# A change to a kernel

A Trainium2 kernel in Tile for eight cores. Each change is traced through the code before it is run; then its result is given, and at the end why.

## The inputs

From the reference program:

~~~python
D_MODEL = 1024
BATCH = 1
SEQ = 512
DEPTH = 2
CTX_LEN = 256
GRID_W = 64
MIX_W = D_MODEL
N_GROUPS = 4
GROUP_W = MIX_W // N_GROUPS
IN_W = 8 * GROUP_W
NA_HEADS = 4
NA_HEAD_DIM = GROUP_W // NA_HEADS
NA_ROWS = 8
NA_COLS = 16
CONV_K = 3
FOURIER_HEADS = 4
FOURIER_DIM = GROUP_W // FOURIER_HEADS
S5_CH = 16
S5_GROUPS = GROUP_W // S5_CH
S5_STATE = 64
PEER_HEADS = 8
PEER_KEYS = 128
PEER_EXPERTS = PEER_KEYS * PEER_KEYS
PEER_TOPK = 16
PEER_QDIM = 256
PEER_HALF = PEER_QDIM // 2
PEER_CHUNK = 128
N_MOD = 6
EPS = 1e-6
NEG = -1e30
kernel_name = "hybrid_natten_conv_fnet_s5_peer_dit"
_drawn_inputs = setup_float32
def setup_float32(seed: int = 0) -> dict:
    key = jax.random.key(0)
    ks = iter(jax.random.split(key, 40))
    f32 = jnp.float32
    def nrm(shape, s):
        return jax.random.normal(next(ks), shape, f32) * s
    D = D_MODEL
    n_idx = jnp.arange(S5_STATE, dtype=f32)
    return {
        "x": nrm((BATCH, SEQ, D), 1.0),
        "c": nrm((BATCH, D), 1.0),
        "ctx": nrm((BATCH, CTX_LEN, D), 1.0),
        "c_ctx": nrm((D,), 1.0),
        "ada_w": nrm((DEPTH, D, N_MOD * D), 0.5 * D ** -0.5),
        "ada_b": nrm((DEPTH, N_MOD * D), 0.02),
        "norm1_g": 1.0 + nrm((DEPTH, D), 0.02),
        "norm2_g": 1.0 + nrm((DEPTH, D), 0.02),
        "w_in": nrm((DEPTH, D, IN_W), D ** -0.5),
        "na_rpb": nrm((DEPTH, NA_HEADS, 2 * NA_ROWS - 1, 2 * NA_COLS - 1), 0.02),
        "conv_w": nrm((DEPTH, CONV_K, GROUP_W), CONV_K ** -0.5),
        "s5_a_re": -0.5 + nrm((DEPTH, 2, S5_GROUPS, S5_STATE), 0.01),
        "s5_a_im": math.pi * n_idx + nrm((DEPTH, 2, S5_GROUPS, S5_STATE), 0.01),
        "s5_b_re": nrm((DEPTH, 2, S5_GROUPS, S5_STATE, S5_CH), (2.0 * S5_CH) ** -0.5),
        "s5_b_im": nrm((DEPTH, 2, S5_GROUPS, S5_STATE, S5_CH), (2.0 * S5_CH) ** -0.5),
        "s5_c_re": nrm((DEPTH, 2, S5_GROUPS, S5_CH, S5_STATE), (2.0 * S5_STATE) ** -0.5),
        "s5_c_im": nrm((DEPTH, 2, S5_GROUPS, S5_CH, S5_STATE), (2.0 * S5_STATE) ** -0.5),
        "s5_log_dt": jax.random.uniform(next(ks), (DEPTH, 2, S5_GROUPS), f32,
                                        minval=math.log(1e-3), maxval=math.log(1e-1)),
        "s5_d": nrm((DEPTH, GROUP_W), 1.0),
        "s5_w_glu": nrm((DEPTH, GROUP_W, GROUP_W), GROUP_W ** -0.5),
        "grp_g": 1.0 + nrm((DEPTH, N_GROUPS, GROUP_W), 0.02),
        "w_out": nrm((DEPTH, MIX_W, D), MIX_W ** -0.5),
        "peer_wq": nrm((DEPTH, D, PEER_HEADS * PEER_QDIM), D ** -0.5),
        "peer_keys": nrm((DEPTH, PEER_HEADS, 2, PEER_KEYS, PEER_HALF), PEER_HALF ** -0.5),
        "peer_u": nrm((DEPTH, PEER_EXPERTS, D), D ** -0.5),
        "peer_v": nrm((DEPTH, PEER_EXPERTS, D), 1.0),
        "final_g": 1.0 + nrm((D,), 0.02),
    }
def setup_float32(seed=0):
    import zlib
    import numpy as np
    out = dict(_drawn_inputs(seed))
    spreads = {}
    factors = {}
    for name, (base, spread) in spreads.items():
        noise = np.random.default_rng([zlib.crc32(name.encode()), seed]).standard_normal(out[name].shape)
        drawn = base * np.exp(spread * noise) if base else spread * noise
        out[name] = __import__('jax').numpy.asarray(drawn.astype(out[name].dtype))
    for name, factor in factors.items():
        out[name] = (out[name] * factor).astype(out[name].dtype)
    return out
def setup_inputs():
    return {k: jnp.asarray(v).astype(jnp.bfloat16) for k, v in setup_float32(0).items()}
~~~

## The kernel

This version passes the check below. Parts that the changes do not touch are left out, as marked.

~~~python
import numpy as np
import ml_dtypes
import concourse.bass as bass
from concourse import mybir
BF = mybir.dt.bfloat16
F32 = mybir.dt.float32
FH = mybir.dt.float16
I32 = mybir.dt.int32
AF = mybir.ActivationFunctionType
OP = mybir.AluOpType
AX = mybir.AxisListType
GROUPS = [list(range(8))]
EPS = 1e-6
SEGS = [(0, 1, 16, 0), (1, 2, 8, 16), (2, 4, 5, 24), (4, 8, 3, 34), (8, 16, 1, 46)]
NCAND = 54
def input_shard_spec():
    ax = ("core_a", "core_b", "hbm")
    return {
        "ada_w": (None, None, ax),
        "ada_b": (None, ax),
        "peer_u": (None, ax, None),
        "peer_v": (None, ax, None),
    }
def _bf(a):
    return np.ascontiguousarray(a).astype(ml_dtypes.bfloat16)
def _consts():
    f8 = np.float64
# ... lines 28 to 81 left out
    io = np.broadcast_to(np.arange(128, dtype=np.int32)[None, :], (128, 128))
    return dict(cb128=_bf(cb128), sel=_bf(sel.reshape(32, 2048)), cs64=cs64.astype(np.float16), hc=hc.astype(np.float16),
                fc=np.ascontiguousarray(fc), gsel=_bf(gsel), io=np.ascontiguousarray(io).astype(np.int32))
def kernel(tc, ins, outs):
    with (
        tc.sbuf_pool(name="pers", bufs=1) as pers,
        tc.sbuf_pool(name="wts", bufs=1) as wts,
        tc.psum_pool(name="psum", bufs=1) as psum,
        tc.tile_pool(name="dram", bufs=1, space=bass.MemoryType.DRAM) as dpool,
    ):
        K(tc, ins, outs, pers, wts, psum, dpool).run()
class K:
    def __init__(self, tc, ins, outs, pers, wts, psum, dpool):
        self.tc, self.nc, self.ins, self.outs = tc, tc.nc, ins, outs
        self.pers, self.wts, self.psum, self.dpool = pers, wts, psum, dpool
    def mm2(self, shape=(128, 2, 512), dt=F32):
        return self.psum.tile(list(shape), dt, name="mm2", tag="mm2", bufs=2)
    def sm(self, shape, dt=F32):
        return self.psum.tile(list(shape), dt, name="sm", tag="sm", bufs=4)
    def bc(self, outt, inn, stream=None, **kw):
        red = "reduce" in kw
        with self.tc.collective(replica_groups=GROUPS, shared_outs=[outt], shared_ins=[inn] if red else [],
                                sems=1, stream=stream) as cc:
            (recv,) = cc.sems
            inc = cc.remote_dma_broadcast_einops(outt, inn, remote_sem=recv, **kw)
            cc.wait_inc(recv, inc, acquire=[outt], acquire_for_writing=[inn] if red else [])
    def fill(self, engs="av"):
        for e in engs:
            if self.fillers:
                self.fillers.pop(0)(self.nc.scalar.copy if e == "a" else self.nc.vector.tensor_copy)
    def gate(self, ap):
        self.ngate = getattr(self, "ngate", 0) + 1
        d = self.dpool.tile([1, ap.shape[-1]], ap.dtype, name=f"gate{self.ngate}")
        self.nc.sync.dma_start(out=d[:], in_=ap)
    def run(self):
        nc, ins, pers = self.nc, self.ins, self.pers
        self.pid = nc.partition_id()
        self.half = self.pid % 2
        self.hd = self.pid // 2
        E = mybir.EngineType
        eng = {E.PE, E.DVE, E.Activation, E.SP}
        self.fillers = []
        with self.tc.sbuf_pool(name="ph_a", bufs=1) as ph:
            with self.tc.manual_schedule(engines=eng):
                self.mods = [None, None]
                self.s5 = [None, None]
                self.bias = [None, None]
                self.win, self.wglu, self.diag = [None, None], [None, None], [None, None]
                self.load_consts(ph)
                self.prep0(ph)
                self.small_dma(0)
                self.ada(ph, 0)
                self.layer0_norm(ph)
                h2 = self.merge(ph, 0)
        with self.tc.sbuf_pool(name="ph_b", bufs=1) as ph:
            with self.tc.manual_schedule(engines=eng):
                self.peer(ph, 0, h2)
                self.next_norm(ph)
        with self.tc.sbuf_pool(name="ph_c", bufs=1) as ph:
            with self.tc.manual_schedule(engines=eng):
                self.gate(self.hT[0:1, 0, 0, 0:2])
                self.fill("avavav")
                self.load_wq_a(1)
                self.front(ph, 1)
                h2 = self.merge(ph, 1)
        with self.tc.sbuf_pool(name="ph_d", bufs=1) as ph:
            with self.tc.manual_schedule(engines=eng):
                self.peer(ph, 1, h2)
                self.final(ph)
    def load_consts(self, ph):
        nc, ins, pers, pid = self.nc, self.ins, self.pers, self.pid
        cst = _consts()
        dr = {k: nc.inline_tensor(v, name="c_" + k) for k, v in cst.items()}
        vrA = ph.tile([44, 128], BF, name="vrA")
        vrB = ph.tile([56, 128], BF, name="vrB")
        nc.vector.memset(vrB[:], 0.0)
        self.xt = []
        for i in range(6):
            t = self.wts.tile([128, 1024], BF, name="UT", tag="UT", bufs=21)
            src = ins["x"][0, 128 * i:128 * i + 128, :] if i < 4 else ins["ctx"][0, 128 * (i - 4):128 * (i - 4) + 128, :]
            self.xt.append((t, src))
        nc.sync.dma_start(out=vrA[0:8, :], in_=ins["c"][0, :].rearrange("(a b) -> a b", b=128))
        nc.sync.dma_start(out=vrA[8:16, :], in_=ins["c_ctx"][:].rearrange("(a b) -> a b", b=128))
        cb = pers.tile([128, 1024], BF, name="cb")
        nc.sync.dma_start(out=cb[:], in_=dr["cb128"][:, :])
        for i in range(2):
            nc.sync.dma_start(out=self.xt[i][0][:], in_=self.xt[i][1])
        nc.sync.dma_start(out=vrA[16:32, :], in_=ins["norm1_g"][:, :].rearrange("l (a b) -> (l a) b", b=128))
        nc.sync.dma_start(out=vrA[32:44, :], in_=ins["ada_b"][:, :].rearrange("l (a b) -> (l a) b", b=128))
        for i in range(2, 6):
# ... lines 172 to 181 left out
        idh = pers.tile([128, 128], FH, name="identh")
        nc.vector.tensor_copy(idh[:], self.ident)
        self.identh = idh[:]
        self.ones = pers.tile([128, 128], BF, name="ones")
        nc.vector.memset(self.ones[:], 1.0)
        self.epst = pers.tile([128, 1], F32, name="epst")
        nc.vector.memset(self.epst[:], EPS)
        pv = self.sm([128, 44], BF)
        nc.tensor.transpose(pv[:], vrA[:], self.ident[0:44, 0:44])
        self.vec = pers.tile([128, 100], F32, name="vec")
        nc.vector.tensor_copy(self.vec[:, 0:44], pv[:])
        def rows(lo, n, ap):
            nc.gpsimd.dma_start(out=vrB[lo - 44:lo - 44 + n, 0:ap.shape[-1]], in_=ap)
        fcst = pers.tile([128, 132], F32, name="fcst")
        gs = pers.tile([2, 128], BF, name="gsel")
        ld = pers.tile([2, 4], BF, name="ldt")
        rows(84, 4, ins["s5_a_re"][:, :, bass.ds(pid * 2, 2), :].rearrange("l d g p -> (l d) (g p)"))
        rows(88, 4, ins["s5_a_im"][:, :, bass.ds(pid * 2, 2), :].rearrange("l d g p -> (l d) (g p)"))
        with nc.allow_non_contiguous_dma("tiny"):
            nc.gpsimd.dma_start(out=ld[:], in_=ins["s5_log_dt"][:, :, bass.ds(pid * 2, 2)].rearrange("l d g -> g (l d)"))
        nc.gpsimd.dma_start(out=fcst[:], in_=dr["fc"][:, :])
        nc.gpsimd.dma_start(out=gs[:], in_=dr["gsel"][:, :])
        rows(44, 16, ins["norm2_g"][:, :].rearrange("l (a b) -> (l a) b", b=128))
        rows(60, 8, ins["final_g"][:].rearrange("(a b) -> a b", b=128))
# ... lines 206 to 208 left out
        crow = ph.tile([128, 128], BF, name="crow")
        for ri, nm in enumerate(("s5_c_re", "s5_c_im")):
            for li in range(2):
                for d in range(2):
                    lo = 64 * ri + 32 * li + 16 * d
                    (nc.gpsimd if li == 0 else nc.sync).dma_start(
                        out=crow[lo:lo + 16, :].rearrange("h (g p) -> h g p", g=2),
                        in_=ins[nm][li, d, bass.ds(pid * 2, 2), :, :].rearrange("g h p -> h g p"))
        self.brow = pers.tile([128, 2, 2, 2, 16], BF, name="brow")
        for ri, nm in enumerate(("s5_b_re", "s5_b_im")):
            nc.gpsimd.dma_start(out=self.brow[:, ri, :, :, :].rearrange("p l d h -> p (l d) h"),
                                in_=ins[nm][:, :, bass.ds(pid * 2, 2), :, :].rearrange("l d g p h -> (g p) (l d) h"))
        self.sel = pers.tile([32, 2, 8, 128], BF, name="sel")
        nc.sync.dma_start(out=self.sel[:].rearrange("p g s c -> p (g s c)"), in_=dr["sel"][:, :])
        self.cs64 = pers.tile([128, 128], FH, name="cs64")
        nc.sync.dma_start(out=self.cs64[:], in_=dr["cs64"][:, :])
        hcst = pers.tile([128, 2624], FH, name="hcst")
# ... lines 226 to 228 left out
        wmb = pers.tile([128, 64], BF, name="wmb")
        self.wm = wmb[:]
        nc.gpsimd.tensor_scalar(wmb[:], hcst[:, 2560:2624], 1.0e30, None, OP.mult)
        self.io = pers.tile([128, 128], I32, name="io")
        nc.sync.dma_start(out=self.io[:], in_=dr["io"][:, :])
# ... lines 234 to 236 left out
        self.itj = pers.tile([128, 128, 12], BF, name="itj")
        nc.gpsimd.iota(self.itj[:], [[1, 128], [0, 12]], base=0, channel_multiplier=0,
                       allow_small_or_imprecise_dtypes=True)
    def consts_b(self):
        nc, pers = self.nc, self.pers
        vrB, gs, ld, crow = self.cb_
        pv = self.sm([128, 56], BF)
        nc.tensor.transpose(pv[:], vrB[:], self.ident[0:56, 0:56])
        nc.vector.tensor_copy(self.vec[:, 44:100], pv[:])
        pl = self.sm([128, 4])
        nc.tensor.matmul(pl[:], lhsT=gs[:], rhs=ld[:], start=True, stop=True)
        self.dt = pers.tile([128, 4], F32, name="dt")
        nc.scalar.activation(self.dt[:], pl[:], AF.Exp)
        pc = self.sm([128, 128], BF)
        nc.tensor.transpose(pc[:], crow[:], self.ident)
        self.cvec = pers.tile([128, 2, 2, 2, 16], F32, name="cvec")
        nc.vector.tensor_copy(self.cvec[:].rearrange("p a b c d -> p (a b c d)"), pc[:])
    def load_ada(self, ph, li):
        ws = []
        for q in range(3):
            w = ph.tile([128, 8, 256], BF, name="adaw", tag="adaw", bufs=3)
            self.nc.sync.dma_start(
                out=w[:], in_=self.ins["ada_w"][li, :, 256 * q:256 * q + 256].rearrange("(k p) c -> p k c", p=128))
            ws.append(w)
        self.adaw[li] = ws
    def prep0(self, ph):
        nc, ins, pid = self.nc, self.ins, self.pid
        own = ph.tile([128, 1024], BF, name="own")
        nc.sync.dma_start(out=own[0:64, :], in_=ins["x"][0, bass.ds(pid * 64, 64), :])
        nc.sync.dma_start(out=own[64:96, :], in_=ins["ctx"][0, bass.ds(pid * 32, 32), :])
        self.xT = self.pers.tile([128, 8, 96], F32, name="xT")
        self.own = own
        self.ss0 = ph.tile([128, 6], F32, name="ss0")
        junk = self.wts.tile([128, 1024], BF, name="UT", tag="UT", bufs=21)
        for i in range(6):
            nc.scalar.activation(junk[:], self.xt[i][:], AF.Square, accum_out=self.ss0[:, i:i + 1])
        th = ph.tile([128, 16], F32, name="siluth")
        nc.scalar.activation(th[:], self.vec[:, 0:16], AF.Tanh, scale=0.5)
        nc.vector.tensor_scalar(th[:], th[:], 0.5, 0.5, OP.mult, OP.add)
        self.sil = self.pers.tile([128, 8, 2], FH, name="sil")
        nc.vector.tensor_tensor(self.sil[:].rearrange("p k s -> p s k"),
                                th[:].rearrange("p (s k) -> p s k", s=2),
                                self.vec[:, 0:16].rearrange("p (s k) -> p s k", s=2), OP.mult)
    def ring(self):
        return self.wts.tile([128, 8, 256], BF, name="ring", tag="ring", bufs=5)
    def ada(self, ph, li):
        nc, ins, pers = self.nc, self.ins, self.pers
        if li not in self.adaw:
            self.load_ada(ph, li)
        ws = self.adaw[li]
        ps = self.sm([128, 6, 2])
        for j in range(6):
            for k in range(8):
                nc.tensor.matmul(ps[:, j, :], lhsT=ws[j // 2][:, k, (j % 2) * 128:(j % 2) * 128 + 128],
                                 rhs=self.sil[:, k, :], start=(k == 0), stop=(k == 7))
        ms = ph.tile([128, 6, 2], F32, name=f"modsend{li}")
        nc.vector.tensor_tensor(ms[:], ps[:], self.vec[:, 32 + 6 * li:38 + 6 * li][:, :, None].to_broadcast([128, 6, 2]), OP.add)
        ma = pers.tile([128, 8, 6, 2], F32, name=f"modall{li}")
        self.bc(ma[:], ms[:], repeat="R p j s -> S p R j s")
        self.ma = getattr(self, "ma", {})
        self.ma[li] = ma
    def ada_recv(self, li):
        nc, ins, pers, ma = self.nc, self.ins, self.pers, self.ma[li]
        m = ma[:].rearrange("p r j s -> p (r j) s").rearrange("p (m k) s -> p m k s", m=6)
        es1 = pers.tile([128, 8, 2], F32, name=f"es1_{li}")
        es2 = pers.tile([128, 8, 2], F32, name=f"es2_{li}")
        for es, mi, vo in ((es1, 1, 16), (es2, 4, 44)):
            nc.vector.scalar_tensor_tensor(es[:], m[:, mi], 1.0,
                                           self.vec[:, vo + 8 * li:vo + 8 * li + 8][:, :, None].to_broadcast([128, 8, 2]),
                                           OP.add, OP.mult)
        self.mods[li] = dict(sh1=m[:, 0], es1=es1[:], g1=m[:, 2], sh2=m[:, 3], es2=es2[:], g2=m[:, 5])
    def layer0_norm(self, ph):
        nc = self.nc
        ss = self.ss0
        rstd = ph.tile([128, 6], F32, name="rstd0")
        self.tc.keep_in_program_order(nc.scalar.preload_act_table_set("natural_log_exp_and_others"))
        nc.scalar.activation(rstd[:], ss[:], AF.Ln, scale=1.0 / 1024, bias=self.epst[:, 0:1])
        nc.scalar.activation(rstd[:], rstd[:], AF.Exp, scale=-0.5)
        for i in range(6):
            nc.vector.tensor_scalar(self.xt[i][:], self.xt[i][:], rstd[:, i:i + 1], None, OP.mult)
        self.consts_b()
        self.s5tab(ph)
        self.ada_recv(0)
        self.gate(self.mods[0]["es1"][0:1, 0, :])
        self.load_keys(0)
        self.start_uv(0)
        self.load_wo(0)
        self.load_wq_a(0)
        hT = self.wts.tile([128, 8, 8, 96], FH, name="hall", tag="hall", bufs=1)
        self.hT = hT
        md = self.mods[0]
        for k in range(8):
            ps = self.sm([128, 768], BF)
            for i in range(6):
                nc.tensor.transpose(ps[:, 128 * i:128 * i + 128], self.xt[i][:, 128 * k:128 * k + 128], self.ident)
            nc.vector.tensor_scalar(hT[:, :, k, 0:64], ps[:, 0:512].rearrange("p (r t) -> p r t", t=64),
                                    md["es1"][:, k, 0:1], md["sh1"][:, k, 0:1], OP.mult, OP.add)
            nc.scalar.activation(hT[:, :, k, 64:96], ps[:, 512:768].rearrange("p (r t) -> p r t", t=32), AF.Identity,
                                 bias=md["sh1"][:, k, 1:2], scale=md["es1"][:, k, 1:2])
        self.small_post(0)
        self.s5mat_a(ph, 0, nc.vector)
        self.s5mat_b(ph, 0, nc.gpsimd)
        self.s5mm_a(ph, 0)
        self.front(ph, 0)
        ps = self.sm([128, 8, 96], BF)
        for k in range(8):
            nc.tensor.transpose(ps[:, k, :], self.own[0:96, 128 * k:128 * k + 128], self.ident[0:96, 0:96])
        nc.vector.tensor_copy(self.xT[:], ps[:])
    def win_dma(self, li):
        nc, ins, pid, hd = self.nc, self.ins, self.pid, self.hd
        w = self.wts.tile([128, 8, 384], BF, name="win", tag="win", bufs=1)
        wv = ins["w_in"][li, :, :].rearrange("(k p) c -> p k c", p=128)
        for src, n, off in ((pid * 32 + 768, 32, 256), (pid * 32 + 1024, 32, 288), (pid * 32 + 1280, 32, 320),
                            (pid * 32 + 1792, 32, 352), (hd * 64, 64, 0), (hd * 64 + 256, 64, 64),
                            (hd * 64 + 512, 64, 128), (hd * 64 + 1536, 64, 192)):
            nc.sync.dma_start(out=w[:, :, off:off + n], in_=wv[:, :, bass.ds(src, n)])
        self.win[li] = w
    def small_dma(self, li):
        nc, ins, pid, hd = self.nc, self.ins, self.pid, self.hd
        if li == 0:
            self.win_dma(0)
        pz = self.pers.tile([15, 128], BF, name=f"rpbz{li}")
        nc.vector.memset(pz[:], 0.0)
        nc.sync.dma_start(out=pz[:, 48:79], in_=ins["na_rpb"][li, bass.ds(hd, 1), :, :].rearrange("o a b -> (o a) b"))
        pd = self.dpool.tile([16, 128], BF, name=f"rpbd{li}")
        nc.sync.dma_start(out=pd[0:15, :], in_=pz[:])
        g = self.pers.tile([128, 2, 256], BF, name=f"wglu{li}")
        nc.sync.dma_start(out=g[:], in_=ins["s5_w_glu"][li, :, :].rearrange("(k p) c -> p k c", p=128))
        self.wglu[li] = g
        br = []
        for i in range(2):
            b = self.pers.tile([128, 8, 64], BF, name=f"brev{li}_{i}")
            for rr in range(4):
                base = 128 * (7 - 4 * i - rr) + 32
                src = pd[:, :].rearrange("a b -> (a b)")[bass.ds(base - 32 * self.half, 1)]
                src = bass.AP(tensor=src.tensor, offset=src.offset, ap=[[1, 32], [128, 8], [1, 64]])
                nc.sync.dma_start(out=b[32 * rr:32 * rr + 32, :, :], in_=src)
            br.append(b)
        self.bias[li] = br
    def small_post(self, li):
        nc = self.nc
        for i in range(2):
            b = self.bias[li][i]
            nc.gpsimd.tensor_tensor(b[:], self.wm[:, None, :].to_broadcast([128, 8, 64]), b[:], OP.add)
        dg = self.pers.tile([96, 3, 32], BF, name=f"diag{li}")
        for k in range(3):
            nc.vector.tensor_scalar(dg[64:96, k, :], self.ident[0:32, 0:32], self.vec[0:32, 94 + 3 * li + k:95 + 3 * li + k], None, OP.mult)
        self.diag[li] = dg
    def s5tab(self, ph):
        nc, pers = self.nc, self.pers
        V = nc.vector
        are = self.vec[:, 84:88]
        aim = self.vec[:, 88:92]
        dt = self.dt[:]
        uid = [0]
        big = ["t15a", "t15b", "t15c", "t15d", "zt"]
        def T(shape, d=F32, p=ph):
            uid[0] += 1
            if shape[-1] == 96:
                return p.tile(shape, d, name=f"s5t_{uid[0]}", tag=big.pop(0))
            return p.tile(shape, d, name=f"s5t_{uid[0]}")
        lam = T([128, 2, 4])
        V.tensor_tensor(lam[:, 0, :], are, dt, OP.mult)
        V.tensor_tensor(lam[:, 1, :], aim, dt, OP.mult)
        V.tensor_scalar(lam[:, 1, :], lam[:, 1, :], float(1.0 / (2 * np.pi)), None, OP.mult)
        n_ = 18
        sh = [128, 2, 2, n_]
        nt = self.ntab[:, None, :, :].to_broadcast(sh)
        l4 = lambda q: lam[:, q, :].rearrange("p (l d) -> p l d", l=2)[:, :, :, None].to_broadcast(sh)
        mag = T(sh)
        V.tensor_tensor(mag[:], nt, l4(0), OP.mult)
        nc.scalar.activation(mag[:], mag[:], AF.Exp)
        tw = float(2 * np.pi * (1 - 2e-7))
        fl = lambda x: x.rearrange("p a b c -> p (a b c)")
        def turns(turn, shape, pairs):
# ... lines 412 to 434 left out
        t8 = T(s8)
        k8 = T(s8, I32)
        f8 = T(s8)
        V.tensor_copy(k8[:], ph_[:, :, :, 16:17])
        V.tensor_copy(f8[:], k8[:])
        V.tensor_tensor(t8[:], ph_[:, :, :, 16:17], f8[:], OP.subtract)
        s96 = [128, 2, 2, 96]
        phc = T(s96)
        V.tensor_tensor(phc[:], self.ctab[:, None, None, :].to_broadcast(s96), t8[:].to_broadcast(s96), OP.mult)
        cosT = pers.tile(s96, F32, name="cosT")
        sinT = pers.tile(s96, F32, name="sinT")
        turns(phc[:], s96, (cosT[:], sinT[:]))
        V.tensor_tensor(pre[:], pre[:], mag[:], OP.mult)
        V.tensor_tensor(pim[:], pim[:], mag[:], OP.mult)
        dat0 = pers.tile([128, 2, 2, 2, 96], F32, name="dat0")
        for li in range(2):
            V.tensor_copy(dat0[:, li], mag[:, li, :, 16:17][:, :, :, None].to_broadcast([128, 2, 2, 96]))
        V.memset(dat0[:].rearrange("p l d r c -> p (l d r) c")[:, :, 0:1], 0.0)
        s4 = [128, 4]
        den = T(s4)
        tmp = T(s4)
        V.tensor_tensor(den[:], are, are, OP.mult)
        V.tensor_tensor(tmp[:], aim, aim, OP.mult)
        V.tensor_tensor(den[:], den[:], tmp[:], OP.add)
        V.reciprocal(den[:], den[:])
        nr = T(s4)
        v4_ = lambda x: x.rearrange("p l d n -> p (l d) n")
        V.tensor_scalar(nr[:], v4_(pre[:])[:, :, 17], -1.0, None, OP.add)
        wre = T(s4)
        wim = T(s4)
        ni = v4_(pim[:])[:, :, 17]
        V.tensor_tensor(wre[:], nr[:], are, OP.mult)
        V.tensor_tensor(tmp[:], ni, aim, OP.mult)
        V.tensor_tensor(wre[:], wre[:], tmp[:], OP.add)
        V.tensor_tensor(wre[:], wre[:], den[:], OP.mult)
        V.tensor_tensor(wim[:], ni, are, OP.mult)
        V.tensor_tensor(tmp[:], nr[:], aim, OP.mult)
        V.tensor_tensor(wim[:], wim[:], tmp[:], OP.subtract)
        V.tensor_tensor(wim[:], wim[:], den[:], OP.mult)
        s16 = [128, 4, 16]
        bre = self.brow[:, 0].rearrange("p l d h -> p (l d) h")
        bim = self.brow[:, 1].rearrange("p l d h -> p (l d) h")
        bbr = T(s16)
        bbi = T(s16)
        t16 = T(s16)
        wr_, wi_ = wre[:][:, :, None].to_broadcast(s16), wim[:][:, :, None].to_broadcast(s16)
        V.tensor_tensor(bbr[:], bre, wr_, OP.mult)
        V.tensor_tensor(t16[:], bim, wi_, OP.mult)
        V.tensor_tensor(bbr[:], bbr[:], t16[:], OP.subtract)
# ... lines 484 to 487 left out
    def s5mat_a(self, ph, li, E):
        nc, pers, tab = self.nc, self.pers, self.tab
        V = nc.vector
        pre, pim = tab["pre"][:, li], tab["pim"][:, li]
        bbr, bbi = tab["bbr"][:, 2 * li:2 * li + 2, :], tab["bbi"][:, 2 * li:2 * li + 2, :]
        def T(shape, nm, d=F32):
            if li == 0 and nm in ("s5mt", "s5mu"):
                return ph.tile(shape, d, name=nm, tag="pT", bufs=2)
            if li == 0 and nm == "s5mf":
                return ph.tile(shape, d, name=nm, tag="big3", bufs=1)
            nm = {"s5mt": "s5mv", "s5mu": "s5mw"}.get(nm, nm)
            return ph.tile(shape, d, name=nm, tag=nm if nm in ("s5mv", "s5mw", "s5mL", "s5mR") else nm + str(li))
        sh = [128, 2, 8, 16]
        tt = T(sh, "s5mt")
        tt2 = T(sh, "s5mu")
        L = T([128, 2, 2, 8, 16], "s5mL", FH)
        def P(x, lo):
            return x[:, :, lo:lo + 8][:, :, :, None].to_broadcast(sh)
        def B(x):
            return x[:, :, None, :].to_broadcast(sh)
        def comb(out, a, b, c, d, op):
            E.tensor_tensor(tt[:], a, b, OP.mult)
            E.tensor_tensor(tt2[:], c, d, OP.mult)
            E.tensor_tensor(out, tt[:], tt2[:], op)
        comb(L[:, :, 0], P(pre, 0), B(bbr), P(pim, 0), B(bbi), OP.subtract)
        comb(L[:, :, 1], P(pre, 0), B(bbi), P(pim, 0), B(bbr), OP.add)
        self.s5[li] = dict(L=L, cos=tab["cos"][:, li], sin=tab["sin"][:, li], dat0=tab["dat0"][:, li])
    def s5mat_b(self, ph, li, E):
        nc, pers, tab = self.nc, self.pers, self.tab
        V = nc.vector
        pre, pim = tab["pre"][:, li], tab["pim"][:, li]
        bbr, bbi = tab["bbr"][:, 2 * li:2 * li + 2, :], tab["bbi"][:, 2 * li:2 * li + 2, :]
        def T(shape, nm, d=F32):
            if li == 0 and nm in ("s5mv", "s5mw"):
                return ph.tile(shape, d, name=nm, tag="pT", bufs=2)
            if li == 0 and nm == "s5mf":
                return ph.tile(shape, d, name=nm, tag="big3", bufs=1)
            nm = {"s5mt": "s5mv", "s5mu": "s5mw"}.get(nm, nm)
            return ph.tile(shape, d, name=nm, tag=nm if nm in ("s5mv", "s5mw", "s5mL", "s5mR") else nm + str(li))
        sh = [128, 2, 8, 16]
        tt = T(sh, "s5mv")
        tt2 = T(sh, "s5mw")
        Rr = T([128, 2, 2, 8, 16], "s5mR", FH)
        Cs = pers.tile([128, 2, 2, 128], FH, name=f"Cs{li}")
        cre, cim = self.cvec[:, 0, li], self.cvec[:, 1, li]
        def P(x, lo):
            return x[:, :, lo:lo + 8][:, :, :, None].to_broadcast(sh)
        def B(x):
            return x[:, :, None, :].to_broadcast(sh)
        def comb(out, a, b, c, d, op):
            E.tensor_tensor(tt[:], a, b, OP.mult)
            E.tensor_tensor(tt2[:], c, d, OP.mult)
            E.tensor_tensor(out, tt[:], tt2[:], op)
        rf = T([128, 2, 2, 8, 16], "s5mf")
        comb(rf[:, :, 0], P(pre, 8), B(cre), P(pim, 8), B(cim), OP.subtract)
        comb(rf[:, :, 1], P(pre, 8), B(cim), P(pim, 8), B(cre), OP.add)
        E.tensor_copy(Rr[:, :, 0], rf[:, :, 0])
        E.tensor_scalar(Rr[:, :, 1], rf[:, :, 1], -1.0, None, OP.mult)
        a8r = pre[:, :, 16:17][:, :, :, None].to_broadcast(sh)
        a8i = pim[:, :, 16:17][:, :, :, None].to_broadcast(sh)
        cs4 = Cs[:].rearrange("p d r (t h) -> p d r t h", t=8)
        comb(cs4[:, :, 0], rf[:, :, 0], a8r, rf[:, :, 1], a8i, OP.subtract)
        comb(tt[:], rf[:, :, 1], a8r, rf[:, :, 0], a8i, OP.add)
        E.tensor_scalar(cs4[:, :, 1], tt[:], -1.0, None, OP.mult)
        self.s5[li].update(Rr=Rr, Cs=Cs)
    def s5mm_a(self, ph, li):
        nc, pers, s5 = self.nc, self.pers, self.s5[li]
        L = s5["L"]
        LT = pers.tile([128, 2, 2, 128], FH, name=f"LT{li}")
        ps = self.sm([128, 4, 128], FH)
        for q in range(4):
            nc.tensor.transpose(ps[:, q, :], L[:, q // 2, q % 2].rearrange("p s h -> p (s h)"), self.identh)
        nc.vector.tensor_copy(LT[:].rearrange("p d r c -> p (d r c)"), ps[:].rearrange("p q c -> p (q c)"))
        s5["LT"] = LT
    def s5mm_b(self, ph, li):
        nc, pers, s5 = self.nc, self.pers, self.s5[li]
        L, Rr = s5["L"], s5["Rr"]
        M = pers.tile([128, 2, 128], FH, name=f"M{li}")
        ms = ph.tile([128, 2, 2, 128], F32, name="s5ms", tag="s5ms")
# ... lines 567 to 573 left out
        for g in range(2):
            nc.scalar.copy(ms[:, g], pms[g][:])
        nc.gpsimd.tensor_tensor(ms[:], ms[:], self.maskfb[:, None, :, :].to_broadcast([128, 2, 2, 128]), OP.mult)
        nc.gpsimd.tensor_tensor(M[:], ms[:, :, 0, :], ms[:, :, 1, :], OP.add)
        s5["M"] = M
    def front(self, ph, li):
        nc, hT, win, s5 = self.nc, self.hT, self.win[li], self.s5[li]
        full = li == 0
        V, A = nc.vector, nc.scalar
# ... lines 583 to 585 left out
        def proj(lo, m):
            ps = self.mm2()
            for n in range(2):
                for k in range(8):
                    nc.tensor.matmul(ps[0:m, n, 0:384], lhsT=win[:, k, lo:lo + m], rhs=hT[:, 4 * n:4 * n + 4, k, :],
                                     start=(k == 0), stop=(k == 7))
            return ps
        nq = 3 if full else 2
        T = 96 if full else 64
        tA = 48 if full else 32
        sndA = ph.tile([128, 8, tA], FH, name="sndA")
        sndB = ph.tile([64, 8, T], BF, name="sndB")
        z = ph.tile([96, 771], BF, name="zcv")
        nc.gpsimd.memset(z[64:96, :], 0.0)
        H = ph.tile([128, 2, 2, 96], FH, name="s5H")
        nc.gpsimd.memset(H[:, 0, :, 0:1], 0.0)
        nc.gpsimd.memset(H[:, 1, :, 31:32], 0.0)
        ps = proj(256, 128)
        uF = ph.tile([32, 768], FH, name="uF", tag="t15a")
        A.copy(xv(uF[:, 256:768]), v4(ps, 96, 32)[:, :, :, 0:64])
        A.copy(cv(uF[:, 0:256]), v4(ps, 96, 32)[:, :, :, 64:96])
        c0 = ph.tile([32, 768], FH, name="cv0")
        c1 = ph.tile([96, 768], FH, name="cv1")
# ... lines 609 to 620 left out
        Ug = ph.tile([128, 2, 96], FH, name="Ug")
        V.tensor_copy(Ug[:], up[:])
        qs = ph.tile([64, 3, 128], FH, name="qs")
        kT = ph.tile([64, 768], FH, name="kT", tag="t15b")
# ... lines 625 to 637 left out
        b = ph.tile([128, 2, 2, 96], F32, name="s5b")
# ... lines 639 to 643 left out
        def scores(i):
            S = self.mm2((128, 1024))
            if i < 2:
                nc.tensor.matmul(S[:, 0:512], lhsT=qs[:, i, :], rhs=kT[:, 0:512], start=True, stop=False)
                nc.tensor.matmul(S[:, 0:512], lhsT=self.perm, rhs=self.bias[li][i][:].rearrange("p a b -> p (a b)"),
                                 start=False, stop=True)
            nc.tensor.matmul(S[:, 512:768], lhsT=qs[:, i, :], rhs=kT[:, 512:768], start=True, stop=True)
            return S
        def smax(i, S):
            lo = 0 if i < 2 else 512
            mx = ph.tile([128, 4], F32, name="mx", tag="mx", bufs=3)
            V.reduce_max(mx[:, 0:1], S[:, lo:768], axis=AX.X)
            V.tensor_scalar(mx[:, 1:2], mx[:, 0:1], -1.0, None, OP.mult)
            P = ph.tile([128, 768], FH, name="P", tag="P", bufs=2)
            A.activation(P[:, lo:768], S[:, lo:768], AF.Exp, bias=mx[:, 1:2], accum_out=mx[:, 2:3])
            return mx, P
        def pnorm(i, mx, P):
            lo = 0 if i < 2 else 512
            V.reciprocal(mx[:, 3:4], mx[:, 2:3])
            V.tensor_scalar(P[:, lo:768], P[:, lo:768], mx[:, 3:4], None, OP.mult)
            pt = self.sm([128, 6, 128], FH)
            for kt in range(lo // 128, 6):
                nc.tensor.transpose(pt[:, kt, :], P[:, 128 * kt:128 * kt + 128], self.identh)
            return pt
        def pev(i, pt, eng):
            k0 = 0 if i < 2 else 4
            pT = ph.tile([128, 6, 128], FH, name="pT", tag="pT", bufs=2)
            eng(pT[:, k0:6, :], pt[:, k0:6, :])
            return pT
        def pout(i, pT):
            k0 = 0 if i < 2 else 4
            for kt in range(k0, 6):
                nc.tensor.matmul(po[:, i, :], lhsT=vt[:, kt, :], rhs=pT[:, kt, :], start=(kt == k0), stop=(kt == 5))
# ... lines 677 to 684 left out
        vv = ph.tile([128, 2, 2, 96], F32, name="s5v")
        t1, t2, t3, t4 = (ph.tile([128, 2, 96], F32, name=f"s5t{q}") for q in range(4))
# ... lines 687 to 692 left out
        gg = ph.tile([128, 2, 2, 96], F32, name="s5g")
# ... lines 694 to 699 left out
        vF = ph.tile([64, 768], FH, name="vF", tag="t15c")
        A.copy(xv(vF[:, 0:512]), v4(pv, 0, 64)[:, :, :, 0:64])
        A.copy(cv(vF[:, 512:768]), v4(pv, 0, 64)[:, :, :, 64:96])
        zF = ph.tile([128, 768], FH, name="zF", tag="t15d")
# ... lines 704 to 709 left out
        vt = ph.tile([128, 6, 64], FH, name="vt")
# ... lines 711 to 725 left out
        Yg = ph.tile([128, 2, 96], FH, name="Yg")
        yps = []
        for g in range(2):
# ... lines 729 to 731 left out
            for d in range(2):
                for r in range(2):
                    nc.tensor.matmul(yp[:], lhsT=s5["Cs"][sl, d, r, :], rhs=H[sl, d, r, :],
                                     start=False, stop=(d == 1 and r == 1))
            yps.append(yp)
        for g in range(2):
            V.tensor_copy(Yg[:, g, :], yps[g][:])
        yo = ph.tile([32, 768], F32, name="s5y", tag="big3", bufs=1)
# ... lines 740 to 748 left out
        zt = ph.tile([128, 6, 128], FH, name="zt", tag="zt")
# ... lines 750 to 771 left out
        for t in range(4):
            for r in range(2):
                nc.tensor.matmul(fp[:, 0:256], lhsT=zt[:, 2 + t, 64 * r:64 * r + 64], rhs=self.dftx[:, t, r, :],
                                 start=(t == 0 and r == 0), stop=(t == 3 and r == 1))
        if full:
            for t in range(2):
                for r in range(2):
                    nc.tensor.matmul(fp[:, 256:384], lhsT=zt[:, t, 64 * r:64 * r + 64], rhs=self.dftc[:, t, r, :],
                                     start=(t == 0 and r == 0), stop=(t == 1 and r == 1))
        rA = ph.tile([128, 8, tA], FH, name="rA")
        rB = ph.tile([64, 8, T], BF, name="rB")
        self.bc(rB[:], sndB[:], rearrange="R p S t -> S p R t")
        po = self.sm([64, 3, 128])
        pout(0, pT0)
        if full:
            pt2 = pnorm(2, mx2, P2)
            pT2 = pev(2, pt2, V.tensor_copy)
        pout(1, pT1)
        if full:
            pout(2, pT2)
        A.copy(sndA[0:64, :, 0:32], po[:, 0:2, :].rearrange("p n (r t) -> p (n r) t", t=32))
        if full:
            A.copy(sndA[0:64, :, 32:48], po[:, 2, :].rearrange("p (r t) -> p r t", t=16))
        V.tensor_copy(sndA[64:128, :, 0:32], fp[:, 0:256].rearrange("p (r t) -> p r t", t=32))
        if full:
            V.tensor_copy(sndA[64:128, :, 32:48], fp[:, 256:384].rearrange("p (r t) -> p r t", t=16))
        self.bc(rA[:], sndA[:], rearrange="R p S t -> S p R t")
        self.rA, self.rB = rA, rB
        if full:
            self.win_dma(1)
            self.load_ada(ph, 1)
            self.small_dma(1)
            self.s5mat_a(ph, 1, nc.gpsimd)
            self.s5mat_b(ph, 1, nc.gpsimd)
    def rms_bc(self, ph, sq, pairs, n, T, div, tag):
        nc = self.nc
        ss = self.sm([128, n, T])
        for i, ks in enumerate(pairs):
            for j, k in enumerate(ks):
                nc.tensor.matmul(ss[:, i, :], lhsT=self.ones[:], rhs=sq[:, k, 0:T], start=(j == 0), stop=(j == len(ks) - 1))
        rs = ph.tile([128, n, T], F32, name="rs_" + tag)
        nc.scalar.activation(rs[:], ss[:], AF.Ln, scale=1.0 / div, bias=self.epst[:, 0:1])
        nc.scalar.activation(rs[:], rs[:], AF.Exp, scale=-0.5)
        return rs
    def parts(self, full):
        return ((0, 0, 64), (1, 64, 96)) if full else ((0, 0, 64),)
    def load_wo(self, li):
        nc, ins, wts = self.nc, self.ins, self.wts
        self.wo = []
        for q in range(4):
            w = self.ring()
            nc.sync.dma_start(out=w[:], in_=ins["w_out"][li, :, 256 * q:256 * q + 256].rearrange("(k p) c -> p k c", p=128))
            self.wo.append(w)
    def vq(self):
        return self.wts.tile([128, 4096], BF, name="VQ", tag="VQ", bufs=2)
    def load_wq_a(self, li):
        nc, ins = self.nc, self.ins
        self.wq = []
        for h in range(2):
            w = self.vq()[:].rearrange("p (k c) -> p k c", k=8)
            nc.sync.dma_start(out=w, in_=ins["peer_wq"][li, :, 512 * h:512 * h + 512].rearrange("(k p) c -> p k c", p=128))
            self.wq += [w[:, :, 0:256], w[:, :, 256:512]]
    def load_wq_b(self, li):
        nc, ins = self.nc, self.ins
        for h in range(4, 8):
            w = self.ring()
            nc.sync.dma_start(out=w[:], in_=ins["peer_wq"][li, :, 256 * h:256 * h + 256].rearrange("(k p) c -> p k c", p=128))
            self.wq.append(w[:])
    def load_keys(self, li):
        nc, ins, wts = self.nc, self.ins, self.wts
        kt = wts.tile([128, 16, 128], BF, name="keysT", tag="keysT", bufs=1)
        kr = self.ring()[:].rearrange("p a b -> p (a b)").rearrange("p (a b) -> p a b", a=16)
        nc.sync.dma_start(out=kr, in_=ins["peer_keys"][li, :, :, :, :].rearrange("h z n c -> n (h z) c"))
        def one(q, ev):
            ps = self.sm([128, 8, 128], BF)
            for m in range(8):
                nc.tensor.transpose(ps[:, m, :], kr[:, 8 * q + m, :], self.ident)
            ev(kt[:, 8 * q:8 * q + 8, :], ps[:])
        self.keysT = kt
        self.fillers += [lambda ev: one(0, ev), lambda ev: one(1, ev)]
    def start_uv(self, li):
# ... lines 853 to 855 left out
        def dma(j):
            u = wts.tile([128, 1024], BF, name="UT", tag="UT", bufs=21)
            nc.sync.dma_start(out=u[:], in_=ins["peer_u"][li, 128 * j:128 * j + 128, :])
            us[j] = u
        def one(j, ev):
            u = us[j]
            ps = self.sm([128, 8, 128], BF)
            for k in range(8):
                nc.tensor.transpose(ps[:, k, :], u[:, 128 * k:128 * k + 128], self.ident)
            ut = wts.tile([128, 8, 128], BF, name="UT", tag="UT", bufs=21)
            ev(ut[:], ps[:])
            self.UT.append(ut)
            if j + ahead < 16:
                dma(j + ahead)
# ... lines 870 to 874 left out
    def merge(self, ph, li):
        nc, md, xT, rA, rB = self.nc, self.mods[li], self.xT, self.rA, self.rB
        V, A = nc.vector, nc.scalar
        full = li == 0
        T = 96 if full else 64
        yT = ph.tile([128, 8, T], FH, name="yT", tag="t15a")
        gT = ph.tile([128, 2, T], FH, name="gT")
# ... lines 882 to 893 left out
        th = ph.tile([128, 2, T], F32, name="glth")
# ... lines 895 to 906 left out
        sq = ph.tile([128, 8, T], BF, name="sqy", tag="t15b")
        A.activation(sq[:], yT[:], AF.Square)
        rs = self.rms_bc(ph, sq, [(0, 1), (2, 3), (4, 5), (6, 7)], 4, T, 256.0, "y")
        yn = ph.tile([128, 8, T], FH, name="yn", tag="t15c")
# ... lines 911 to 913 left out
        sq = ph.tile([128, 8, T], BF, name="sqx", tag="t15d")
        xe = ph.tile([128, 8, T], F32, name="xe", tag="big3", bufs=1)
# ... lines 916 to 939 left out
        h2 = self.pers.tile([128, 8, 96], FH, name="h2s", tag="h2s", bufs=1)
        self.normtail(ph, ss, xe, T, full, md["sh2"], h2)
        self.ha = self.wts.tile([128, 8, 8, T], FH, name="hall", tag="hall", bufs=1)
# ... lines 943 to 948 left out
        else:
            h2c = self.pers.tile([128, 8, T], FH, name="h2c")
            V.tensor_copy(h2c[:], h2[:, :, 0:T])
            h2 = h2c
            self.bc(self.ha[:], h2[:], repeat="R p k t -> S p R k t")
        return h2
    def normtail(self, ph, ss, xe, T, full, sh, dst):
        V, A = self.nc.vector, self.nc.scalar
        rs = ph.tile([128, 1, T], F32, name="rs_x")
        A.activation(rs[:], ss[:], AF.Ln, scale=1.0 / 1024, bias=self.epst[:, 0:1])
        A.activation(rs[:], rs[:], AF.Exp, scale=-0.5)
        V.tensor_tensor(xe[:], xe[:], rs[:, 0:1, :].to_broadcast([128, 8, T]), OP.mult)
        for s, a, b in self.parts(full):
            V.tensor_tensor(dst[:, :, a:b], xe[:, :, a:b], sh[:, :, s:s + 1].to_broadcast([128, 8, b - a]), OP.add)
    def next_norm(self, ph):
        hs = self.pers.tile([128, 8, 96], FH, name="h2s", tag="h2s", bufs=1)
        ss, xe = self.nstate
        self.normtail(ph, ss, xe, 96, True, self.mods[1]["sh1"], hs)
        self.hT = self.wts.tile([128, 8, 8, 96], FH, name="hall", tag="hall", bufs=1)
        self.bc(self.hT[:], hs[:], repeat="R p k t -> S p R k t")
    def vload(self, li, q):
        v = self.vq()[:].rearrange("p (j c) -> p j c", j=16)
        self.nc.sync.dma_start(out=v, in_=self.ins["peer_v"][li, :, 256 * q:256 * q + 256].rearrange("(j p) c -> p j c", p=128))
        self.V.append(v)
    def topk(self, ph, li, h2):
        nc = self.nc
        V, A = nc.vector, nc.scalar
        full = li == 0
        T = 96 if full else 64
        R, HH = (96, 8) if full else (128, 4)
        qT = ph.tile([128, 16, T], FH, name="qT")
        sr = ph.tile([R, 128], F32, name="sr")
        P = ph.tile([R, HH, 2, 16], F32, name="Ptop")
        def proj(q):
            ps = self.sm([128, 4, T])
            for m in range(4):
                w = self.wq[2 * q + m // 2]
                for k in range(8):
                    nc.tensor.matmul(ps[:, m, :], lhsT=w[:, k, (m % 2) * 128:(m % 2) * 128 + 128], rhs=h2[:, k, 0:T],
                                     start=(k == 0), stop=(k == 7))
            A.copy(qT[:, 4 * q:4 * q + 4, :], ps[:])
        def tops(s_, m0):
            sp = ph.tile([R, 4, 128], F32, name="sp", tag="sp", bufs=2)
            V.scalar_tensor_tensor(sp[:].bitcast(I32), s_[:].bitcast(I32), -128,
                                   self.io[0:R, None, :].to_broadcast([R, 4, 128]), OP.bitwise_and, OP.bitwise_or)
            for m in range(4):
                p = P[:, (m0 + m) // 2, m % 2, :]
                V.max(p[:, 0:8], sp[:, m, :])
                V.match_replace(sr[:], p[:, 0:8], sp[:, m, :], -3.0e38)
                V.max(p[:, 8:16], sr[:])
        def score(s_, lo, m, qm):
            nc.tensor.matmul(s_[lo:lo + T, m, :], lhsT=qT[:, qm, :], rhs=self.keysT[:, qm, :], start=True, stop=True)
# ... lines 1001 to 1017 left out
        I1 = ph.tile([R, HH, 16], I32, name="I1")
        I2 = ph.tile([R, HH, 16], I32, name="I2")
        V.tensor_scalar(I1[:], Pi[:, :, 0, :], 127, 7, OP.bitwise_and, OP.logical_shift_left)
        V.tensor_scalar(I2[:], Pi[:, :, 1, :], 127, None, OP.bitwise_and)
        p3 = ph.tile([R, HH, 2, 1], F32, name="p3")
        V.tensor_scalar(p3[:], P[:, :, :, 3:4], -5.1e-4, None, OP.add)
        V.tensor_tensor(P[:], P[:], p3[:].to_broadcast([R, HH, 2, 16]), OP.subtract)
        cand = ph.tile([R, HH, NCAND], F32, name="cand")
        cidx = ph.tile([R, HH, NCAND], I32, name="cidx")
# ... lines 1027 to 1036 left out
        T16 = ph.tile([R, HH, 16], F32, name="T16")
# ... lines 1038 to 1041 left out
        NS = HH * 16
        tr = ph.tile([R, 3, NS], FH, name="tr")
        ex = ph.tile([R, HH, 16], F32, name="ex")
        V.tensor_tensor(ex[:], T16[:], T16[:, :, 0:1].to_broadcast([R, HH, 16]), OP.subtract)
        ji = ph.tile([R, 2, NS], I32, name="ji")
# ... lines 1047 to 1051 left out
    def topk_exp(self, ph):
        ex = self.tk[4]
        self.nc.scalar.activation(ex[:], ex[:], AF.Exp)
        self.tc.keep_in_program_order(self.nc.scalar.preload_act_table_set("gelu_apprx_tanh_and_others"))
    def topk_fin(self, ph):
        nc, V = self.nc, self.nc.vector
        R, HH, NS, T, ex, tr = self.tk
        sm_ = ph.tile([R, HH], F32, name="smx")
        V.reduce_sum(sm_[:], ex[:], axis=AX.X)
        V.reciprocal(sm_[:], sm_[:])
        V.tensor_tensor(tr[:, 0, :].rearrange("p (h k) -> p h k", h=HH), ex[:], sm_[:, :, None].to_broadcast([R, HH, 16]), OP.mult)
        tp = self.sm([NS, 3, R], FH)
        for q in range(3):
            nc.tensor.transpose(tp[:, q, :], tr[:, q, :], self.identh[0:R, 0:R])
        sd = ph.tile([128, 3, T], FH, name="sd")
# ... lines 1067 to 1072 left out
    def peer(self, ph, li, h2):
        nc, md, xT = self.nc, self.mods[li], self.xT
        V, A = nc.vector, nc.scalar
        full = li == 0
        T = 96 if full else 64
        TC = T // 4
        ha = self.ha
        self.topk(ph, li, h2)
        self.V = []
# ... lines 1082 to 1085 left out
        G = ph.tile([128, 4, 8, 16, TC], FH, name="G", tag="G")
        TS = TC // 2
        gsb = {}
        def onehot(half):
            ch, hf = half // 2, half % 2
            if hf == 0:
                gsb[ch] = ph.tile([128, 8, 16, TC], FH, name="gs", tag="gs", bufs=2)
# ... lines 1093 to 1096 left out
            a2 = ph.tile(sh, FH, name="oh2", tag="oh2", bufs=2)
            a1 = ph.tile(sh, FH, name="oh1", tag="oh1", bufs=2)
# ... lines 1099 to 1110 left out
        def gmul(j, c0, c1):
            n = c1 - c0
            av = act[j][:].rearrange("p r (c t) -> p c r t", c=4)[:, c0:c1]
            V.tensor_tensor(av, av, G[:, c0:c1, :, j, :], OP.mult)
# ... lines 1115 to 1119 left out
        for j in range(16):
# ... lines 1121 to 1129 left out
            aj = self.wts.tile([128, 8, T], BF, name="UT", tag="UT", bufs=21)
# ... lines 1131 to 1143 left out
        sq = ph.tile([128, 8, T], BF, name="oh1", tag="oh1", bufs=2)
        xe = ph.tile([128, 8, T], F32, name="oh1", tag="oh1", bufs=2) if full else None
# ... lines 1146 to 1163 left out
        for q in range(4):
            rsend = ph.tile([128, 8, 2, T], BF, name="rsend", tag="gs", bufs=2)
# ... lines 1166 to 1179 left out
            ro = ph.tile([128, 8, 2, T], BF, name="oh2", tag="oh2", bufs=2)
            self.bc(ro[:], rsend[:], rearrange="R p S k t -> S p R k t")
            ros[q] = ro
            if q == 0 and full:
                self.load_wo(1)
                self.load_keys(1)
            if q < 2:
                self.vload(li, q + 2)
            if q == 1 and full:
                self.start_uv(1)
        finish(3)
        self.nstate = (ss, xe)
    def final(self, ph):
        nc, xT = self.nc, self.xT
        V, A = nc.vector, nc.scalar
        ss, _ = self.nstate
        rs = ph.tile([128, 1, 64], F32, name="rs_f")
        A.activation(rs[:], ss[:], AF.Ln, scale=1.0 / 1024, bias=self.epst[:, 0:1])
        A.activation(rs[:], rs[:], AF.Exp, scale=-0.5)
        yf = ph.tile([128, 8, 64], BF, name="yf")
        ov = self.outs[0][0, :, :].rearrange("(r p) c -> p r c", p=64)
        obs, oas = [], []
        for hf in range(2):
            for k in range(4 * hf, 4 * hf + 4):
                V.scalar_tensor_tensor(yf[:, k, :], xT[:, k, 0:64], self.vec[:, 60 + k:61 + k], rs[:, 0, :], OP.mult, OP.mult)
            ps = self.sm([64, 4, 128], BF)
            for k in range(4):
                nc.tensor.transpose(ps[:, k, :], yf[:, 4 * hf + k, :], self.ident)
            ob = ph.tile([64, 512], BF, name=f"ob{hf}")
            (A.copy if hf else V.tensor_copy)(ob[:], ps[:].rearrange("p k c -> p (k c)"))
            oa = ph.tile([64, 8, 512], BF, name="oa", tag="gs", bufs=2)
            self.bc(oa[:], ob[:], repeat="R p c -> S p R c")
            oas.append(oa)
        for hf in range(2):
            nc.sync.dma_start(out=ov[:, :, 512 * hf:512 * hf + 512], in_=oas[hf][:])
~~~

## The check

Each version is built for the chip and then run in the instruction-level simulator with its race detector on. The run must end, and the outputs must be finite and agree with the reference within bounds. A version can fail by a data race, a semaphore race, a deadlock, NaN or inf, wrong values, a read of memory that it has not written, or a refusal by the build. The simulator fills memory that was never written with NaN and refuses most reads of bytes that still belong to an earlier tile. Tile gives a tile its slot at its first write; tiles of one tag take their slots in the order in which the code first writes them, while other ready work may be reordered; a deadlock over slots is found when the kernel is built.

## Change 1, to the kernel above

~~~diff
--- before.py
+++ after.py
@@ -109,6 +109,11 @@
         for e in engs:
             if self.fillers:
                 self.fillers.pop(0)(self.nc.scalar.copy if e == "a" else self.nc.vector.tensor_copy)
+    def last_pool(self):
+        for i in reversed(self.nc.cur_bb.bb.instructions):
+            if i.engine == mybir.EngineType.Pool and type(i).__name__.startswith("InstRemoteDMABroadcast"):
+                return i
+        raise ValueError("no broadcast traced")
     def gate(self, ap):
         self.ngate = getattr(self, "ngate", 0) + 1
         d = self.dpool.tile([1, ap.shape[-1]], ap.dtype, name=f"gate{self.ngate}")
@@ -121,7 +126,7 @@
         E = mybir.EngineType
         eng = {E.PE, E.DVE, E.Activation, E.SP}
         self.fillers = []
-        with self.tc.sbuf_pool(name="ph_a", bufs=1) as ph:
+        with self.tc.sbuf_pool(name="ph_a", bufs=1, reuse_waits="tile") as ph:
             with self.tc.manual_schedule(engines=eng):
                 self.mods = [None, None]
                 self.s5 = [None, None]
@@ -133,18 +138,18 @@
                 self.ada(ph, 0)
                 self.layer0_norm(ph)
                 h2 = self.merge(ph, 0)
-        with self.tc.sbuf_pool(name="ph_b", bufs=1) as ph:
+        with self.tc.sbuf_pool(name="ph_b", bufs=1, reuse_waits="tile") as ph:
             with self.tc.manual_schedule(engines=eng):
                 self.peer(ph, 0, h2)
                 self.next_norm(ph)
-        with self.tc.sbuf_pool(name="ph_c", bufs=1) as ph:
+        with self.tc.sbuf_pool(name="ph_c", bufs=1, reuse_waits="tile") as ph:
             with self.tc.manual_schedule(engines=eng):
                 self.gate(self.hT[0:1, 0, 0, 0:2])
                 self.fill("avavav")
                 self.load_wq_a(1)
                 self.front(ph, 1)
                 h2 = self.merge(ph, 1)
-        with self.tc.sbuf_pool(name="ph_d", bufs=1) as ph:
+        with self.tc.sbuf_pool(name="ph_d", bufs=1, reuse_waits="tile") as ph:
             with self.tc.manual_schedule(engines=eng):
                 self.peer(ph, 1, h2)
                 self.final(ph)
@@ -289,7 +294,7 @@
             for k in range(8):
                 nc.tensor.matmul(ps[:, j, :], lhsT=ws[j // 2][:, k, (j % 2) * 128:(j % 2) * 128 + 128],
                                  rhs=self.sil[:, k, :], start=(k == 0), stop=(k == 7))
-        ms = ph.tile([128, 6, 2], F32, name=f"modsend{li}")
+        ms = pers.tile([128, 6, 2], F32, name=f"modsend{li}")
         nc.vector.tensor_tensor(ms[:], ps[:], self.vec[:, 32 + 6 * li:38 + 6 * li][:, :, None].to_broadcast([128, 6, 2]), OP.add)
         ma = pers.tile([128, 8, 6, 2], F32, name=f"modall{li}")
         self.bc(ma[:], ms[:], repeat="R p j s -> S p R j s")
@@ -314,8 +319,6 @@
         nc.scalar.activation(rstd[:], rstd[:], AF.Exp, scale=-0.5)
         for i in range(6):
             nc.vector.tensor_scalar(self.xt[i][:], self.xt[i][:], rstd[:, i:i + 1], None, OP.mult)
-        self.consts_b()
-        self.s5tab(ph)
         self.ada_recv(0)
         self.gate(self.mods[0]["es1"][0:1, 0, :])
         self.load_keys(0)
@@ -333,6 +336,8 @@
                                     md["es1"][:, k, 0:1], md["sh1"][:, k, 0:1], OP.mult, OP.add)
             nc.scalar.activation(hT[:, :, k, 64:96], ps[:, 512:768].rearrange("p (r t) -> p r t", t=32), AF.Identity,
                                  bias=md["sh1"][:, k, 1:2], scale=md["es1"][:, k, 1:2])
+        self.consts_b()
+        self.s5tab(ph)
         self.small_post(0)
         self.s5mat_a(ph, 0, nc.vector)
         self.s5mat_b(ph, 0, nc.gpsimd)
@@ -384,7 +389,7 @@
         self.diag[li] = dg
     def s5tab(self, ph):
         nc, pers = self.nc, self.pers
-        V = nc.vector
+        V = nc.gpsimd
         are = self.vec[:, 84:88]
         aim = self.vec[:, 88:92]
         dt = self.dt[:]
@@ -456,7 +461,7 @@
         V.tensor_tensor(den[:], are, are, OP.mult)
         V.tensor_tensor(tmp[:], aim, aim, OP.mult)
         V.tensor_tensor(den[:], den[:], tmp[:], OP.add)
-        V.reciprocal(den[:], den[:])
+        nc.vector.reciprocal(den[:], den[:])
         nr = T(s4)
         v4_ = lambda x: x.rearrange("p l d n -> p (l d) n")
         V.tensor_scalar(nr[:], v4_(pre[:])[:, :, 17], -1.0, None, OP.add)
@@ -801,8 +806,9 @@
             self.win_dma(1)
             self.load_ada(ph, 1)
             self.small_dma(1)
-            self.s5mat_a(ph, 1, nc.gpsimd)
-            self.s5mat_b(ph, 1, nc.gpsimd)
+            with self.tc.issue_after(self.last_pool()):
+                self.s5mat_a(ph, 1, nc.gpsimd)
+                self.s5mat_b(ph, 1, nc.gpsimd)
     def rms_bc(self, ph, sq, pairs, n, T, div, tag):
         nc = self.nc
         ss = self.sm([128, n, T])
~~~

### Trace

**Step 1. The hunks in order.**
- `last_pool` is a new helper. It scans `cur_bb.bb.instructions` backwards for a Pool instruction whose type name starts with `InstRemoteDMABroadcast`.
- The four phase pools `ph_a` to `ph_d` gain `reuse_waits="tile"`.
- `modsend{li}` moves from `ph` to `pers`, shape `[128, 6, 2]` F32, 48 bytes per partition.
- In `layer0_norm`, `self.consts_b()` and `self.s5tab(ph)` leave their place before `self.ada_recv(0)` and return after the `hT` loop, before `small_post(0)`. They touch `vec[:, 44:100]`, `dt`, `cvec`, three `sm` PSUM tiles and the tables.
- `s5tab` sets `V = nc.gpsimd`, and its one `reciprocal` becomes `nc.vector`.
- The layer-1 calls of `s5mat_a` and `s5mat_b` are wrapped in `issue_after(self.last_pool())`.

**Step 2. The helper and `issue_after`.** Does `last_pool` find a broadcast? It is called at the end of `front(ph, 0)`, after `self.bc(rA[:], sndA[:], ...)`, which calls `cc.remote_dma_broadcast_einops`. The class name and issuing engine of that instruction are not printed, so the `ValueError` cannot be excluded from these lines, though nothing suggests it. The edge goes from an earlier instruction to later ones on the same engine, so it points with trace order. Could the wrapped work hold up something the broadcast needs? The broadcast sends `sndA`, written by ScalarE and VectorE from `po` and `fp`; none of those reads the layer-1 `L`, `Rr` or `Cs`. No cycle follows.

**Step 3. `reuse_waits` and `modsend`.** `ms` is written by the VectorE add in `ada(ph, 0)` and again under the name `modsend1` for layer 1, and read by the broadcast. In `pers` with one buffer per distinct name, nothing later takes its bytes, so a slow send cannot meet a new writer. Growth is 96 bytes over two layers before padding, which is small. What `reuse_waits="tile"` does inside the builder is not printed; its effect is left open.

**Step 4. `s5tab` on GpSimd.** Does any operand lie in PSUM, which the Trainium skill's PSUM page bars to GpSimd? `are` and `aim` are slices of `self.vec`, a `pers` tile. `dt` is `pers`, written by `nc.scalar.activation(self.dt[:], pl[:], AF.Exp)`, so the PSUM read stays on ScalarE. `ntab`, `ctab` and `brow` are named as SBUF constants or `pers` tiles, with `ntab` and `ctab` assigned in omitted lines. No printed operand of `V` is PSUM. Lines 412 to 434 and 484 to 487 are left out, so the body of `turns` cannot be checked, nor can float-to-int32 rounding of `V.tensor_copy(k8[:], ...)` on this engine. `den` goes GpSimd, then VectorE for the reciprocal, then GpSimd; Tile's access tracking supplies those waits. GpSimd following GpSimd here stays on the same partitions, so the cross-core hazard in the GPSIMD page does not arise for the printed lines.

**Step 5. PSUM slots around the moved calls.** `sm` has four slots. The `hT` loop makes eight `ps` tiles of `[128, 768]` BF16, 1536 bytes, one bank each. Trip 4 waits for trip 0's two readers, and trip 7 waits for trip 3's. After it, `consts_b` makes `pv`, `pl` and `pc`, each consumed by one copy or activation before the next use. All readers of the loop tiles depend on `md` and `xt`, never on a `consts_b` tile by the slot route. No slot cycle appears.

**Step 6. What the moved block used to provide before the new place.** Every value written by `consts_b` has to be checked for readers now ahead of it.
- `self.dt` and `self.cvec` are read by `s5tab` and `s5mat_b`, both after the new place.
- `self.vec[:, 94 + ...]` is read by `small_post(0)`, after it.
- `self.tab` is read by `s5mat_a(ph, 0, nc.vector)`, after it.
- `self.vec[:, 44:100]` has another reader: `ada_recv`.

**Step 7. `ada_recv(0)` by hand.** The loop is `for es, mi, vo in ((es1, 1, 16), (es2, 4, 44))`, with operand `self.vec[:, vo + 8 * li:vo + 8 * li + 8]` and li=0.
- First trip: `es1`, mi=1, columns 16 to 24. They were filled by `nc.vector.tensor_copy(self.vec[:, 0:44], pv[:])` in `load_consts`. Good.
- Second and last trip: `es2`, mi=4, columns 44 to 52.

Who has written columns 44 to 52? The norm2 gain rows are staged by `rows(44, 16, ins["norm2_g"]...)` into `vrB[0:16]`, which is the staging tile and not `vec`. They reach `vec` only through `nc.tensor.transpose(pv[:], vrB[:], ...)` and `nc.vector.tensor_copy(self.vec[:, 44:100], pv[:])` in `consts_b`. That call is now later in the program, after the `hT` loop.

**Step 8. Could another writer or the scheduler rescue it?** Printed writes of `vec` are the copy to `0:44` and the copy to `44:100`. There is no memset of `vec`; the memsets in `load_consts` are of `vrB`, `ones` and `epst`. Omitted lines 172 to 181 precede `self.vec = pers.tile(...)`, so they cannot write it. Lines 206 to 208 follow the `rows` calls; `consts_b` unpacks `self.cb_`, and a write of the same columns there would make its copy redundant, so they do not look like a writer, though they are unseen.

Can reordering put the copy first? Both the reading `scalar_tensor_tensor` and the copy are VectorE instructions inside `manual_schedule(engines=eng)`, with DVE in `eng`. Even without that, the tracer sees the read first and the write second, so it records a write-after-read edge: the copy waits for the read. On each of the eight cores, and on every schedule, the read comes first.

**Step 9. Consequence.** `vec` is a `pers` tile with one buffer, and columns 44 to 52 of its 100 F32 columns have never been written when read. The simulator holds NaN there. The instruction computes (m + 1.0) × NaN into `es2`, all of `[128, 8, 2]`. `md["es2"]` is stored in `self.mods[0]` as a view of that tile and is never recomputed, so the later copy into `vec` does not heal it. `merge`'s use of it is partly left out, but the faulty read has already happened. For layer 1 the columns are 52 to 60, read after `consts_b` has run.

**Step 10. Remaining places.** `gate(self.mods[0]["es1"][0:1, 0, :])` reads `es1`, which is sound. The `hT` loop uses `es1` and `sh1` only, so it stays finite. `final` reads `vec[:, 60 + k]` long after `consts_b`. `own`, `xT` and the ring loads are untouched by the move.

**Step 11. Weighing.** The certain fault is the second trip of `ada_recv(0)`, which reads `vec[:, 44:52]` ahead of its only printed writer. It holds on every schedule. The unseen `turns` body on GpSimd and the unprinted builder option could cause a refusal, but only as a possibility. The same fault could be reported as a NaN in `es2`; its nature is a read of memory never written, so the forecast is that class.

Verdict before the run: it reads memory that it has not written, or goes out of bounds (chance of passing: 4 in 100).

### Result

The version read memory that it had not written, or went out of bounds.

~~~text
concourse.bass_interp.WorkerFailure: Worker process crashed during simulation: 1 (exit code 1), 2 (exit code 1), 3 (exit code 1), 4 (exit code 1), 5 (exit code 1), 6 (exit code 1), 7 (exit code 1), 8 (exit code 1)
Worker 1 raised RuntimeError: Attempt to read data for sbuf tensor vec_152 (id: 21) accessed memory that's uninitialized
(The other workers' errors are in this exception's `raised`, and on stderr.)
~~~

## Trying a fix

Step 7 found it: the message's tensor `vec_152` is `self.vec`, and its uninitialized bytes are columns 44 to 52 in the `es2` trip. A repair must run that trip after `consts_b`; splitting it off keeps both moved calls behind the `hT` loop, which needs only `es1`.

~~~diff
--- before.py
+++ after.py
@@ -306,9 +306,13 @@
         es1 = pers.tile([128, 8, 2], F32, name=f"es1_{li}")
         es2 = pers.tile([128, 8, 2], F32, name=f"es2_{li}")
-        for es, mi, vo in ((es1, 1, 16), (es2, 4, 44)):
-            nc.vector.scalar_tensor_tensor(es[:], m[:, mi], 1.0,
-                                           self.vec[:, vo + 8 * li:vo + 8 * li + 8][:, :, None].to_broadcast([128, 8, 2]),
-                                           OP.add, OP.mult)
         self.mods[li] = dict(sh1=m[:, 0], es1=es1[:], g1=m[:, 2], sh2=m[:, 3], es2=es2[:], g2=m[:, 5])
+        self.ada_gain(li, "es1", 1, 16)
+        if li:
+            self.ada_gain(li, "es2", 4, 44)
+    def ada_gain(self, li, key, mi, vo):
+        m = self.ma[li][:].rearrange("p r j s -> p (r j) s").rearrange("p (m k) s -> p m k s", m=6)
+        self.nc.vector.scalar_tensor_tensor(self.mods[li][key], m[:, mi], 1.0,
+                                            self.vec[:, vo + 8 * li:vo + 8 * li + 8][:, :, None].to_broadcast([128, 8, 2]),
+                                            OP.add, OP.mult)
     def layer0_norm(self, ph):
         nc = self.nc
@@ -338,4 +342,5 @@
                                  bias=md["sh1"][:, k, 1:2], scale=md["es1"][:, k, 1:2])
         self.consts_b()
+        self.ada_gain(0, "es2", 4, 44)
         self.s5tab(ph)
         self.small_post(0)
~~~

Layer 0 now writes `es2` after the copy into `vec[:, 44:100]` and before `merge`; layer 1 keeps both gains in `ada_recv`. No tile, byte or semaphore count is added. The failed run had already got through the build. What it may have hidden is numerical: the float-to-int32 copies in `s5tab` on GpSimd, partly in left-out lines, and races under `reuse_waits`. These weigh less than the closed fault. Chance of passing: 77 in 100.

The patched version passed the check.

The pass confirms the cause: only the `es2` instruction gained a later place, and the read error went. This cures the fault, since the gains are in `vec` first; both moved calls stay behind the `hT` loop, and of layer 0's two gains only `es2` waits, for the copy in `consts_b` and not for `s5tab`. The hidden numerical or race faults that the forecast feared did not show; the patched version was not run on a chip. "needs only `es1`" is too narrow: the `hT` loop reads `sh1` too.

## Why change 1 failed

The deciding rule comes from the code and the message: a column of a tile must be written before VectorE reads it, and under Tile's access tracking a read traced first cannot wait for a later writer; the writer waits for it. The original kernel was protected by calling `self.consts_b()` before `self.ada_recv(0)`. A chip would be harmed too (not run): `es2` would be formed from leftover bytes and is not recomputed in the printed lines.

The trace in hindsight. The forecast was right. Steps 7 and 8, which decided it, hold. The run reached simulation, so the `ValueError` doubt of step 2 and the refusal doubt of step 11 did not occur in the build; the patched version passes with `V = nc.gpsimd` kept, in the simulator only. Step 2 rested on an unprinted class name, step 4 on left-out `turns`, and step 8 partly on unseen lines 206 to 208. The message gives no columns; the patched version, which puts just that trip later, bears out that the columns had no earlier writer there. Step 3's layer-1 `modsend1` rests on a call of `ada` that is not printed. The simulator stopped at the read, before step 9's NaN could matter.

To carry over. When a block of setup calls is moved later, list every column range it writes and check each reader that now runs ahead of it, including loops whose later trips index a different range of the same tile.
